# Transformer layer: two attention branches, gated merge, routed mixture of experts

A Trainium2 kernel in raw Bass, and a series of changes to it. Each change is traced through the code, then its result is given.

Raw engine programs run side by side and are ordered only by counted semaphores. SP streams the weights of `w_in` in chunks through `RAW` = 3 slots of `w_raw`; the scalar engine writes the upper part `w_hi`, the vector engine the remainder `w_lo`, and the tensor engine multiplies both with the normalised input `x_hi`, `x_lo`. Early on, one matmul of the distance table into `PS` bank 7 gives `tvec`, which goes through DRAM to become the bias of the first attention branch, while the pool engine prepares the second branch with `mask_b`. After the gated merge and output projection, logits over 16 column blocks feed `routing`. A loop over pairs of expert items then gathers rows, runs the gated expert and adds results into `h` through `combine` on the tensor engine and `add_parts` on the vector engine.

## The inputs

The reference program's inputs, by name, type and shape:

~~~text
x: float32 [1, 512, 2048]
norm1_g: float32 [1, 2048]
w_in: float32 [1, 2048, 8704]
q_norm_a: float32 [1, 128]
k_norm_a: float32 [1, 128]
sink_a: float32 [1, 8]
q_norm_b: float32 [1, 128]
k_norm_b: float32 [1, 128]
rpb_b: float32 [1, 8, 15, 31]
w_up_a: float32 [1, 1024, 2048]
w_up_b: float32 [1, 1024, 2048]
w_out: float32 [1, 2048, 2048]
rel_bias_table: float32 [32, 8]
norm2_g: float32 [1, 2048]
w_router_group: float32 [1, 2048, 4]
b_router_group: float32 [1, 4]
w_router_expert: float32 [1, 2048, 32]
b_router_expert: float32 [1, 32]
w_gate: float32 [1, 32, 2048, 512]
w_up: float32 [1, 32, 2048, 512]
w_down: float32 [1, 32, 512, 2048]
~~~

## The kernel

This version passes the check below. Parts that the changes do not touch are left out, as marked.

~~~python
from contextlib import ExitStack
import numpy as np
import concourse.bass as bass
from concourse import mybir
F32 = mybir.dt.float32
F32R = mybir.dt.float32r
U32 = mybir.dt.uint32
I32 = mybir.dt.int32
ALU = mybir.AluOpType
ACT = mybir.ActivationFunctionType
AX = mybir.AxisListType.X
ds = bass.ds
P = 128
D = 2048
S = 512
KT = D // P
NT = S // P
HD = 128
A_HEADS, A_KV, A_GROUP = 8, 2, 4
B_HEADS = 8
HEADS = A_HEADS + B_HEADS
BUCKETS, WINDOW, MAXDIST = 32, 128, 128
GRID_W, ROWS = 64, S // 64
NB_ROWS, NB_COLS = 8, 16
QC = GRID_W // NT
KC = 2 * QC
B_START = [min(max(QC * b - NB_COLS // 2, 0), GRID_W - KC) for b in range(NT)]
B_KIND = [(QC * b - B_START[b]) // 8 for b in range(NT)]
A_WIDTH, A_KVW, B_WIDTH = A_HEADS * HD, A_KV * HD, B_HEADS * HD
COL_QA = 0
COL_KA = A_WIDTH
COL_VA = COL_KA + A_KVW
COL_QB = COL_VA + A_KVW
COL_KB = COL_QB + B_WIDTH
COL_VB = COL_KB + B_WIDTH
COL_GA = COL_VB + B_WIDTH
COL_GB = COL_GA + D
GROUPS, PER_GROUP, EXPERTS, F = 4, 8, 32, 512
LOG = GROUPS + EXPERTS
EPS = 1e-6
NEG = -1e30
SLOTS = 64
MORE = S // SLOTS - 1
XTRA = 2 * S // SLOTS
ITEMS = EXPERTS + XTRA + 1
RPB_W = 2 * NB_COLS - 1 + 2 * NB_COLS
RAW, SPLIT = 3, 2
CH_A = 0
CH_B = CH_A + 2 * (A_KV * 2 + A_HEADS)
CH_M = CH_B + 6 * B_HEADS
CH_O = CH_M + 6 * KT
CH_END = CH_O + NT * 8
def a_keys(b):
    return (P if b == 0 else 0), (2 * P if b == NT - 1 else 3 * P)
class Chain:
    def __init__(self, eng, sem):
        self.eng, self.sem, self.base, self.n = eng, sem, 0, 0
    def link(self, ins):
        self.n += 1
        ins.then_inc(self.sem, 1)
        return ins
    def wait(self, back=0):
        self.eng.wait_ge(self.sem, self.base + (self.n - back))
    def do(self, ins):
        self.link(ins)
        self.wait()
    def loop(self, i, first, per):
        self.start, self.per, self.rounds = self.base + self.n, per, None
        self.base, self.n = (i - first) * per + self.start, 0
    def done(self, rounds):
        assert self.n == self.per, (self.n, self.per)
        self.base, self.n = 0, self.start + rounds * self.per
def bc(ap, n):
    return bass.AP(ap.tensor, ap.offset, [list(x) for x in ap.ap] + [[0, n]])
def wide_of(ap, n):
    return bass.AP(ap.tensor, ap.offset, [list(ap.ap[0]), [0, n]])
def rep(ap, n):
    a = [list(x) for x in ap.ap]
    return bass.AP(ap.tensor, ap.offset, a[:1] + [[0, n]] + a[1:])
def build(nc, x, norm1_g, w_in, q_norm_a, k_norm_a, sink_a, q_norm_b, k_norm_b, rpb_pad, w_up_a, w_up_b,
# ... lines 81 to 84 left out
    with ctx:
        at = [0]
        def sb(name, shape, dt, offset):
            size = 4 * int(np.prod(shape[1:]))
            at[0] = offset + size
            return nc.alloc_sbuf_tensor_at(name, shape, dt, offset=offset)
        def sem(name):
            return ctx.enter_context(nc.semaphore(name))
        K = 1024
# ... lines 94 to 193 left out
        PS = ctx.enter_context(nc.psum_tensor("PS", [P, 8, S], F32))
# ... lines 195 to 222 left out
        def settle(eng, passed):
            eng.sem_inc(passed, 1)
# ... lines 225 to 233 left out
        def _(sp):
            for t in range(NT):
                sp.dma_start(xt[:, t, :], x_v[:, t, :]).then_inc(s_x[t], 16)
                if t == 0:
                    sp.dma_start(gb[:], bass.AP(norm1_g.tensor, 0, [[0, P], [1, D]])).then_inc(s_row, 16)
                    sp.dma_start(mats[:], c_mats).then_inc(s_const, 16)
            def chunk(n, src):
                if not isinstance(n, int) or n >= RAW:
                    sp.wait_ge(s_wlo, n - (RAW - 1))
                    if not isinstance(n, int):
                        settle(sp, s_sp_passed)
                slot = chunk.slot % RAW
                chunk.slot += 1
                k = src.shape[1]
                sp.dma_start(w_raw[:, slot, :].rearrange("p (k c) -> p k c", k=k), src).then_inc(s_raw[slot], 16)
            chunk.slot = 0
            for n in range(RAW):
                chunk(n, win[:, 8 * (n % 2):8 * (n % 2) + 8, ds((COL_KA, COL_VA)[n // 2], P)])
            def bias_a_by_distance():
                sp.wait_ge(s_tv, 1)
                sp.dma_start(tvec_d, tvec[:]).then_inc(s_tvd, 16)
                sp.wait_ge(s_tvd, 16)
                sp.dma_start(bias_d, bass.AP(tvec_d.tensor, P - 1, [[S, A_HEADS], [-1, P], [1, 3 * P]])).then_inc(s_tvd, 16)
                sp.dma_start(mask_b[:], c_maskb).then_inc(s_maskb, 16)
            def bias_a(hh):
                if hh:
                    sp.wait_ge(s_negm, hh)
                else:
                    sp.wait_ge(s_tvd, 32)
                sp.dma_start(bias[:, 0:2, :].rearrange("p a b -> p (a b)")[:, 0:3 * P], bias_d[hh]).then_inc(s_bias, 16)
            def bias_b(h_):
                if not isinstance(h_, int):
                    sp.wait_ge(s_bias_ready, h_)
                    settle(sp, s_sp_passed)
                sp.dma_start(wide[:].rearrange("p k c -> p (k c)"),
                             wide_d[ds(h_, 1), :, :].rearrange("o p c -> (o p) c")).then_inc(s_wide_in, 16)
            def spread(h_, r):
                sp.dma_start(wide_d[h_].rearrange("(i r) (k c) -> r k i c", r=ROWS, k=ROWS)[r],
                             bass.AP(rpb_pad.tensor, (h_ * (2 * NB_ROWS - 1) + NB_ROWS - 1 - r) * RPB_W + NB_COLS - 1,
                                     [[RPB_W, ROWS], [-1, QC], [1, 3 * QC]])).then_inc(s_wide, 16)
            n = 0
            for g in range(A_KV):
                cols = [COL_KA + HD * g, COL_VA + HD * g] + [COL_QA + HD * (A_GROUP * g + a) for a in range(A_GROUP)]
                for i, c in enumerate(cols):
                    for f in range(2):
                        if n >= RAW:
                            chunk(n, win[:, 8 * f:8 * f + 8, ds(c, P)])
                        if n == 5:
                            bias_a_by_distance()
                        if n >= 9 and (n - 9) % 12 in (0, 2, 4, 6):
                            bias_a(A_GROUP * ((n - 9) // 12) + (n - 9) % 12 // 2)
                        for i_ in range(3 * n, min(3 * n + 3, B_HEADS * ROWS)):
                            spread(i_ // ROWS, i_ % ROWS)
                        n += 1
            assert n == CH_B
            sp.wait_ge(s_wide, 16 * B_HEADS * ROWS)
            def b_head(h_, first):
                for i, c in enumerate((COL_QB, COL_KB, COL_VB)):
                    for f in range(2):
                        chunk(h_ * 6 + (CH_B + 2 * i + f), win[:, 8 * f:8 * f + 8, ds(h_ * HD + c, P)])
                        if first and f == 1 and i < 2:
                            bias_a(A_HEADS - 2 + i)
                        if i == 1 and f == 1:
                            bias_b(h_)
            b_head(0, True)
            with sp.Fori(1, B_HEADS) as h_:
                b_head(h_, False)
# ... lines 301 to 311 left out
            wd_v = w_down.rearrange("l e (j p c) n -> p (l e) j c n", j=2, p=P)
            def load_gate(e, c, odd):
                sp.dma_start((wg_s, wg_odd)[odd][:, 4 * c:4 * c + 4, :],
                             wg_v[:, ds(e, 1), 4 * c:4 * c + 4, :].rearrange("p o k f -> p (o k) f")).then_inc(s_wg[odd][c], 16)
            def load_up(e, c):
                sp.dma_start(wu_s[:, 4 * c:4 * c + 4, :], wu_v[:, ds(e, 1), 4 * c:4 * c + 4, :].rearrange("p o k f -> p (o k) f")).then_inc(s_wu[c], 16)
            def load_down(e, c):
                sp.dma_start(wd_s[:, c, :], wd_v[:, ds(e, 1), c // 2, c % 2, :].rearrange("p o n -> p (o n)")).then_inc(s_wd[c], 16)
# ... lines 320 to 369 left out
            item_loads(EXPERTS - 1, EXPERTS - 1)
            sp.wait_ge(s_r2, 1)
            extra_pairs = sp.value_load(nitem[0:1, 1:2], min_val=0, max_val=XTRA // 2)
            with sp.If(extra_pairs > 0):
# ... lines 374 to 378 left out
            for t in range(NT):
                sp.wait_ge(s_added, items * 8 + (2 * t + 4))
                settle(sp, s_sp_passed)
                sp.dma_start(out_v[:, t, :], h[:, t, :]).then_inc(s_out, 16)
            sp.wait_ge(s_out, 16 * NT)
        @block.gpsimd
        def _(pool):
            pool.memset(eps[:, 0:1], EPS).then_inc(s_eps, 1)
            pool.memset(eps[:, 1:2], EPS * HD).then_inc(s_eps, 1)
            gp = pool
            gp.dma_start(onehot[:], c_onehot).then_inc(s_oh, 16)
            gp.dma_start(mask_a[:], c_maska).then_inc(s_oh, 16)
            gp.dma_start(small["table"][0:BUCKETS, :], rel_bias_table).then_inc(s_oh, 16)
            for i, (qn, kk) in enumerate(((q_norm_a, k_norm_a), (q_norm_b, k_norm_b))):
                gp.dma_start(gq[:, i:i + 1], qn.rearrange("l d -> d l"), allow_slow_non_contiguous=True).then_inc(s_cst2, 16)
                gp.dma_start(gk[:, i:i + 1], kk.rearrange("l d -> d l"), allow_slow_non_contiguous=True).then_inc(s_cst2, 16)
            gp.dma_start(sink[:], bass.AP(sink_a.tensor, 0, [[0, P], [1, A_HEADS]])).then_inc(s_cst2, 16)
            gp.dma_start(g2m[:], norm2_g.rearrange("l (p k) -> (l p) k", p=P)).then_inc(s_wrg, 16)
            gp.dma_start(g2c[:], norm2_g.rearrange("l (k p) -> (l p) k", p=P), allow_slow_non_contiguous=True).then_inc(s_wrg, 16)
            gp.dma_start(rb[:, 0:GROUPS], bass.AP(b_router_group.tensor, 0, [[0, P], [1, GROUPS]])).then_inc(s_wrg, 16)
            gp.dma_start(rb[:, GROUPS:LOG], bass.AP(b_router_expert.tensor, 0, [[0, P], [1, EXPERTS]])).then_inc(s_wrg, 16)
            gp.dma_start(ramp4[:], c_ramp[:, 0:16]).then_inc(s_wrg, 16)
            pool.wait_ge(s_maskb, 16)
            with pool.Fori(0, B_HEADS) as h_:
                pool.wait_ge(s_wide_in, h_ * 16 + 16)
# ... lines 404 to 411 left out
            gp.dma_start(rt["iota"][:], c_ramp[:, 160:160 + SLOTS]).then_inc(s_idx, 16)
            gp.dma_start(rt["ent"][:].rearrange("p a b -> p (a b)"), c_entry).then_inc(s_idx, 16)
            pool.wait_ge(s_chunk, CH_END)
            gp.dma_start(token[:], c_tokens).then_inc(s_tok, 16)
# ... lines 416 to 433 left out
        def grid(ap, kind):
            return ap if kind == 0 else ap.rearrange("p (r c) -> p r c", r=ROWS)
        def tokens(buf, kind):
            return buf[:] if kind == 0 else buf[:].rearrange("p (c r) -> p r c", r=ROWS)
        def o_view(buf, hh, kind):
            v = buf[:, ds(hh, 1), :]
            if kind == 0:
                return v.rearrange("p o c -> p (o c)")
            return v.rearrange("p o (r c) -> p (o c) r", r=ROWS)
        def o_psum(kind):
            return PS[:, 6, :] if kind == 0 else PS[:, 6, :].rearrange("p (c r) -> p c r", r=ROWS)
        @block.scalar
        def _(act):
            own = Chain(act, s_act)
            act_fn = nc.scalar.activation
            act.wait_ge(s_eps, 2)
            act_fn(es[:, 0:1], eps[:, 0:1], ACT.Sqrt, bias=eps[:, 0:1])
            def x_rms(t):
                act.wait_ge(s_x[t], 16)
                own.do(act_fn(junk[:], xt[:, t, :], ACT.Square, accum_out=ssx[:, t:t + 1]))
                act_fn(rsx[:, t:t + 1], ssx[:, t:t + 1], ACT.Sqrt, bias=eps[:, 0:1], scale=1.0 / D).then_inc(s_xsq, 1)
            def x_upper(t):
                for G in range(4 * t, 4 * t + 4):
                    kk = G % 4
                    act.wait_ge(s_xtr, G + 1)
                    act_fn(x_hi[:, 4 * kk:4 * kk + 4, t * P:t * P + P],
                           PS[:, G % 8, :].rearrange("p (k c) -> p k c", k=4), ACT.Copy).then_inc(s_xhi, 1)
            def split(n, python_n):
                r, b = python_n % RAW, python_n % SPLIT
                act.wait_ge(s_raw[r], (n - r) // RAW * 16 + 16 if isinstance(n, int) else split.raw(n, r))
                if not isinstance(n, int) or n >= SPLIT:
                    act.wait_ge(s_chunk, n - (SPLIT - 1))
                act_fn(w_hi[:, b, :], w_raw[:, r, :], ACT.Copy).then_inc(s_whi, 1)
            def q_tile(hh, bank, kind, need, vtr, first=False):
                act.wait_ge(s_chunk, need)
                if not first:
                    act.wait_ge(s_sc, hh)
                act_fn(tokens(q_hi, kind), grid(PS[:, bank, :], kind), ACT.Copy,
                       scale=gq[:, kind:kind + 1]).then_inc(s_qhi, 1)
                act.wait_ge(s_vtr, vtr)
                if not first:
                    act.wait_ge(s_qsum, hh)
                act_fn(tokens(sq, kind), grid(PS[:, bank, :], kind), ACT.Square).then_inc(s_sqq, 1)
            def q_root(hh, kind, first=False):
                act.wait_ge(s_qsum, hh + 1)
                if not first:
                    act.wait_ge(s_rq, hh)
                col = PS[:, 7 if kind == 0 else 4, 0:4]
                act_fn(rqs[:], col, ACT.Sqrt, bias=eps[:, 1:2]).then_inc(s_rqs, 1)
            def k_tile(kv, hh, bank, kind, need, first=False):
                act.wait_ge(s_chunk, need)
                if not first:
                    act.wait_ge(s_klo, kv)
                    act.wait_ge(s_qsum, hh)
                act_fn(kn[:], PS[:, bank, :], ACT.Copy, scale=gk[:, kind:kind + 1]).then_inc(s_kg, 1)
                act_fn(sq[:], PS[:, bank, :], ACT.Square).then_inc(s_sqk, 1)
            def k_root(kv, bank, p_used):
                act.wait_ge(s_ksum, kv + 1)
                if p_used is not None:
                    act.wait_ge(s_ptr, p_used)
                act_fn(rk[:], PS[:, bank, :], ACT.Sqrt, bias=eps[:, 0:1], scale=1.0 / HD).then_inc(s_rks, 1)
            def k_split(kv, kind, sc_used):
                act.wait_ge(s_kn, kv + 1)
                if sc_used is not None:
                    act.wait_ge(s_sc, sc_used)
                act_fn(tokens(k_hi, kind), grid(kn[:], kind), ACT.Copy).then_inc(s_khi, 1)
            def v_tile(kv, kind, bank, need):
                act.wait_ge(s_chunk, need)
                act.wait_ge(s_ksum, kv + 1)
                act_fn(tokens(vt, kind), grid(PS[:, bank, :], kind), ACT.Copy).then_inc(s_vt, 1)
            def v_copy(kv, src, pv_used):
                act.wait_ge(s_vtr, kv + 1)
                if pv_used is not None:
                    act.wait_ge(s_pv, pv_used)
                n = src.shape[1]
                act_fn(v_t[:, 0:n // P, :].rearrange("p a b -> p (a b)"), src, ACT.Copy).then_inc(s_vtc, 1)
            def exps(hh, kind, bias_col):
                act.wait_ge(s_negm, hh + 1)
                for b in range(NT):
                    lo, hi = a_keys(b) if kind == 0 else (0, 2 * P)
                    ins = act_fn(prob[:, b, lo:hi], prob[:, b, lo:hi], ACT.Exp, bias=negm[:, b:b + 1],
                                 accum_out=den[:, b:b + 1])
                    if kind or b < NT - 1:
                        ins.then_inc(s_exp, 1)
                if kind == 0:
                    act_fn(es[:], negm[:], ACT.Exp, bias=bias_col).then_inc(s_exp, 1)
            def p_copy(hh, kind, first=False):
                act.wait_ge(s_ptr, hh + 1)
# ... lines 522 to 530 left out
            def o_split(hh, kind):
                act.wait_ge(s_pv, hh + 1)
                act_fn(o_view(o_hi, hh, kind), o_psum(kind), ACT.Copy).then_inc(s_ohi, 1)
# ... lines 534 to 650 left out
            def merged_split(j):
                act.wait_ge(s_mg, j + 1)
                act_fn(m_hi[:, j, :], m_raw[:, j, :], ACT.Copy).then_inc(s_mhi, 1)
# ... lines 654 to 656 left out
            def h_squares(nn):
                for t in range(NT):
                    act.wait_ge(s_h, 4 * nn + t + 1)
                    if nn or t:
                        act.wait_ge(s_sqh, 4 * nn + t)
                    act_fn(PS[:, 6, :], h[:, t, nn * S:nn * S + S], ACT.Square,
                           accum_out=ssh[:, 4 * t + nn:4 * t + nn + 1]).then_inc(s_sqh, 1)
            def h_copy(k):
                act.wait_ge(s_htr, k + 1)
                if k >= 2:
                    act.wait_ge(s_lg, k - 1)
                act_fn((h_t, h_t2)[k % 2][:], PS[:, 4 + k % 2, :], ACT.Copy).then_inc(s_htc, 1)
            for nn in range(NT):
                for c in range(8):
                    n = CH_O + 8 * nn + c
                    if n + 1 < CH_END:
                        split(n + 1, n + 1)
                    if nn == 0 and c < 7:
                        merged_split(2 * c + 2)
                        merged_split(2 * c + 3)
                    if nn and c == 0:
                        h_squares(nn - 1)
                    if nn and 2 <= c < 6:
                        h_copy(4 * (nn - 1) + c - 2)
            h_squares(NT - 1)
            for k in range(4 * NT - 4, 4 * NT):
                if k == 4 * NT - 1:
                    act.wait_ge(s_M, 1)
                    act_fn(rhs_[:], ssum[:], ACT.Sqrt, bias=eps[:, 0:1], scale=1.0 / D).then_inc(s_rh, 1)
                h_copy(k)
            act.wait_ge(s_M, 2)
            act_fn(rt["eg"][:], rt["gd"][:], ACT.Exp).then_inc(s_lgc, 1)
            act.wait_ge(s_M, 4)
            act_fn(rt["e2"][:], rt["e2"][:], ACT.Exp).then_inc(s_lgc, 1)
            act.wait_ge(s_r1, 1)
            items = act.value_load(nitem[0:1, 0:1], min_val=EXPERTS, max_val=EXPERTS + XTRA)
            act.wait_ge(s_nreg, 1)
            def rows_scaled(i, first):
                act.wait_ge(s_gath, i * 16 + 16)
                act_fn(xg[:], xg[:], ACT.Copy, scale=tab[0:SLOTS, 2, ds(i, 1)]).then_inc(s_xs, 1)
            rows_scaled(0, True)
            with act.Fori(0, items) as i:
                rows_scaled(i + 1, False)
# ... lines 700 to 703 left out
                act_fn(y_hi[:], PS[:, 4:6, :].rearrange("p a b -> p (a b)"), ACT.Copy,
                       scale=tab[:, 1, ds(i, 1)]).then_inc(s_yhi, 1)
        def routing(dve, own, V):
            R = {k: v for k, v in rt.items()}
            a = {k: v[:] for k, v in rt.items()}
            tt, ts, stt = V.tensor_tensor, V.tensor_scalar, V.scalar_tensor_tensor
            def top(sc, best, ramp, sel, n, tmp_score, tmp_max):
                own.do(V.reduce_max(best, sc, AX))
                own.do(tt(tmp_score, sc, bc(best, n), ALU.subtract))
                own.do(stt(out=tmp_score, in0=tmp_score, scalar=0.0, in1=ramp, op0=ALU.is_equal, op1=ALU.mult))
                own.do(V.reduce_max(tmp_max, tmp_score, AX))
                own.do(tt(sel, tmp_score, bc(tmp_max, n), ALU.is_equal))
            for name in ("nb", "xa", "xb"):
                own.link(V.memset(R[name][:, 0:16], 0.0))
            own.link(V.memset(R["before"][:, 0, :], 0.0))
            dve.wait_ge(s_sqh, 16)
            V.reduce_sum(ssum[:], ssh[:].rearrange("p (t n) -> p t n", t=NT), AX).then_inc(s_M, 1)
            dve.wait_ge(s_rh, 1)
            own.do(V.reciprocal(rh[:], rhs_[:]))
            dve.wait_ge(s_idx, 48)
            own.do(V.tensor_copy(R["ent"][:, 2, :].rearrange("p (k t) -> p k t", k=2), rep(rh[:], 2)))
            own.link(ts(a["twos"], a["iota"][:, 0:XTRA // 2], 2.0, None, ALU.mult))
            own.do(ts(a["steps"], a["iota"][:, 1:MORE + 1], float(SLOTS), None, ALU.mult))
            dve.wait_ge(s_lg, 4 * NT)
            for t in range(NT):
                own.link(stt(out=R["L"][:, t, :], in0=PS[:, 7, t * LOG:t * LOG + LOG], scalar=rh[:, t:t + 1], in1=rb[:],
                             op0=ALU.mult, op1=ALU.add))
            own.wait()
            g = R["L"][:, :, 0:GROUPS]
            e = R["L"][:, :, GROUPS:LOG].rearrange("p t (g e) -> p t g e", g=GROUPS)
            ramp4v = ramp4[:].rearrange("p (t g) -> p t g", t=NT)
            own.do(V.reduce_max(a["gm"], g, AX))
            tt(a["gd"], g, bc(a["gm"], 4), ALU.subtract).then_inc(s_M, 1)
            dve.wait_ge(s_M, 2)
            own.do(stt(out=a["gs"], in0=a["gd"], scalar=0.0, in1=ramp4v, op0=ALU.is_equal, op1=ALU.mult))
            own.do(V.reduce_max(a["gx"], a["gs"], AX))
# ... lines 740 to 751 left out
            dve.sem_inc(s_M, 1)
            tt(a["e2"], a["v2"], a["v1"], ALU.subtract).then_inc(s_M, 1)
            M = a["M12"].rearrange("p k t e -> p (k t) e")
            prf = a["pr"].rearrange("p k t e -> p (k t) e")
# ... lines 756 to 764 left out
            own.do(V.tensor_copy(R["ent"][:, 1, :], a["w12"].rearrange("p k t -> p (k t)")))
            dve.wait_ge(s_pos, 2)
            counts, ranks = PS[:, 1, 128:160], PS[:, 1, 0:128]
            own.do(tt(a["over"], bc(counts, MORE), rep(a["steps"], EXPERTS), ALU.is_gt))
# ... lines 769 to 814 left out
            own.do(ts(a["eidf"], a["eidf"], float(EXPERTS - 1), None, ALU.min))
            V.tensor_copy(eid[:], a["eidf"]).then_inc(s_r2, 1)
        @block.vector
        def _(dve):
            own = Chain(dve, s_dve)
            V = nc.vector
            def x_scale(t):
                dve.wait_ge(s_xsq, t + 1)
                if t == 0:
                    dve.wait_ge(s_row, 16)
                own.do(V.reciprocal(rx[:, t:t + 1], rsx[:, t:t + 1]))
                V.scalar_tensor_tensor(out=xt[:, t, :], in0=xt[:, t, :], scalar=rx[:, t:t + 1], in1=gb[:],
                                       op0=ALU.mult, op1=ALU.mult).then_inc(s_xn, 1)
            def x_lower(t):
                for G in range(4 * t, 4 * t + 4):
                    kk = G % 4
                    dve.wait_ge(s_xhi, G + 1)
                    hi = x_hi[:, 4 * kk:4 * kk + 4, t * P:t * P + P].bitcast(F32)
                    V.tensor_tensor(x_lo[:, 4 * kk:4 * kk + 4, t * P:t * P + P],
                                    PS[:, G % 8, :].rearrange("p (k c) -> p k c", k=4), hi, ALU.subtract).then_inc(s_xlo, 1)
            def split(n, python_n):
                r, b = python_n % RAW, python_n % SPLIT
                dve.wait_ge(s_whi, n + 1)
                V.tensor_tensor(w_lo[:, b, :], w_raw[:, r, :], w_hi[:, b, :].bitcast(F32), ALU.subtract).then_inc(s_wlo, 1)
            def q_tile(hh, bank, kind):
                dve.wait_ge(s_qhi, hh + 1)
                dve.wait_ge(s_sqq, hh + 1)
                V.scalar_tensor_tensor(out=tokens(q_lo, kind), in0=grid(PS[:, bank, :], kind),
                                       scalar=gq[:, kind:kind + 1], in1=tokens(q_hi, kind).bitcast(F32), op0=ALU.mult, op1=ALU.subtract).then_inc(s_qlo, 1)
# ... lines 844 to 869 left out
            def normalise(hh, kind):
                dve.wait_ge(s_exp, (hh + 1) * 4)
                if kind == 0:
                    own.do(V.tensor_tensor(den[:], den[:], es[:], ALU.add))
                own.do(V.reciprocal(rden[:], den[:]))
                for b in range(NT):
                    lo, hi = a_keys(b) if kind == 0 else (0, 2 * P)
                    ins = V.tensor_scalar(prob[:, b, lo:hi], prob[:, b, lo:hi], rden[:, b:b + 1], None, ALU.mult)
                    ins.then_inc(s_p, 1)
            def k_norm(kv):
                dve.wait_ge(s_rks, kv + 1)
                own.do(V.reciprocal(rk[:], rk[:]))
                V.tensor_tensor(kn[:], kn[:], rk[:], ALU.mult).then_inc(s_kn, 1)
            def k_split(kv, kind):
                dve.wait_ge(s_khi, kv + 1)
                V.tensor_tensor(tokens(k_lo, kind), grid(kn[:], kind), tokens(k_hi, kind).bitcast(F32),
                                ALU.subtract).then_inc(s_klo, 1)
            def o_split(hh, kind):
                dve.wait_ge(s_ohi, hh + 1)
                V.tensor_tensor(o_view(o_lo, hh, kind), o_psum(kind), o_view(o_hi, hh, kind).bitcast(F32),
                                ALU.subtract).then_inc(s_olo, 1)
            x_scale(0)
            x_scale(1)
            x_lower(0)
            x_scale(2)
            x_lower(1)
            x_scale(3)
            x_lower(2)
            split(0, 0)
            x_lower(3)
            for g in range(A_KV):
                for s in range(12):
                    split(12 * g + s + 1, 12 * g + s + 1)
                    last = A_GROUP * g - 1
                    if g == 0 and s == 0:
                        dve.wait_ge(s_pos, 1)
                        V.tensor_tensor(tvec[:], PS[0:A_HEADS, 7, :], mask_a[:], ALU.add).then_inc(s_tv, 1)
                    if s == 0 and g:
                        q_tile(last, 1, 0)
                    if s == 1 and g:
                        o_split(last - 1, 0)
                        softmax(last, 0, sink[:, last:last + 1])
                        normalise(last, 0)
                    if s == 3:
                        if g:
                            o_split(last, 0)
                        k_norm(g)
                    if s == 4:
                        k_split(g, 0)
# ... lines 919 to 956 left out
            def merge_b(j):
                dve.wait_ge(s_sgb, j + 1)
                dve.wait_ge(s_ta, j + 1)
                dve.wait_ge(s_chunk, j * 6 + (CH_M + 6))
                own.do(V.tensor_tensor(sig_b[:], sig_b[:], PS[:, 6, :], ALU.mult))
                out_ap = m_raw[:, j, :] if isinstance(j, int) else m_raw[:, ds(j, 1), :].rearrange("p o c -> p (o c)")
                V.tensor_tensor(out_ap, t_a[:], sig_b[:], ALU.add).then_inc(s_mg, 1)
            def m_steps(j, first):
                hh, kv = HEADS, A_KV + B_HEADS
# ... lines 966 to 987 left out
            def merged_split(j):
                dve.wait_ge(s_mhi, j + 1)
                V.tensor_tensor(m_lo[:, j, :], m_raw[:, j, :], m_hi[:, j, :].bitcast(F32), ALU.subtract).then_inc(s_mlo, 1)
# ... lines 991 to 993 left out
            def h_add(nn):
                dve.wait_ge(s_xres, 32 * (nn + 1))
                dve.wait_ge(s_chunk, CH_O + 8 * nn + 8)
                for t in range(NT):
                    hv = h[:, t, nn * S:nn * S + S]
                    V.tensor_tensor(hv, PS[:, t, :], x_part(t), ALU.add).then_inc(s_h, 1)
            def x_part(t):
                return x_res[:, t, :] if t < 3 else x_last[:]
# ... lines 1002 to 1019 left out
            g2b = bc(g2m[:], SLOTS)
            def x_copy(i):
                dve.wait_ge(s_xt2, i + 1)
                V.tensor_tensor(xT[:], PS[:, 2:4, :].rearrange("p a (k s) -> p (a k) s", s=SLOTS), g2b,
                                ALU.mult).then_inc(s_xTc, 1)
            def add_parts(i, parts):
                for r in parts:
                    t, m, bank = r // 2, r % 2, (2, 6)[r % 2]
                    dve.wait_ge(s_comb, i * 8 + (r + 1))
                    hv = h[:, t, :].rearrange("p (f m c) -> p m f c", f=2, m=2)[:, m]
                    V.tensor_tensor(hv, hv, PS[:, bank:bank + 2, :], ALU.add).then_inc(s_added, 1)
            dve.wait_ge(s_tok, 16)
            dve.wait_ge(s_r2, 1)
            V.tensor_scalar(y_hi[:].rearrange("p (a b) -> p a b", a=2), rep(token[:], 2), 0.0, None, ALU.mult)
            V.tensor_scalar(y_lo[:].rearrange("p (a b) -> p a b", a=2), rep(token[:], 2), 0.0, None, ALU.mult)
            V.tensor_scalar(place[:], token[:], 0.0, None, ALU.mult).then_inc(s_ylo, 1)
            dve.sem_inc(s_added, 2)
            dve.wait_ge(s_hd, 16 * NT)
            x_copy(0)
            with dve.Fori(0, items) as i:
                own.loop(i, 0, 2)
                add_parts(i, range(6))
                dve.wait_ge(s_sgm, i + 1)
                own.do(V.tensor_tensor(t1[:], sg[:], PS[:, 0, 0:F // 2], ALU.mult))
                V.tensor_tensor(hs[:], t1[:], PS[:, 1, 0:F // 2], ALU.mult).then_inc(s_hs, 1)
# ... lines 1045 to 1052 left out
                V.scalar_tensor_tensor(out=y_lo[:], in0=PS[:, 4:6, :].rearrange("p a b -> p (a b)"), scalar=cur[:, 1:2],
                                       in1=y_hi[:].bitcast(F32), op0=ALU.mult, op1=ALU.subtract).then_inc(s_ylo, 1)
            add_parts(items, range(8))
        @block.tensor
        def _(pe):
            mm = nc.tensor.matmul
            pe.wait_ge(s_const, 16)
            for G in range(16):
                t, kk = G // 4, G % 4
                if kk == 0:
                    pe.wait_ge(s_xn, t + 1)
                if G >= 8:
                    pe.wait_ge(s_xlo, G - 7)
                for q in range(4):
                    k = 4 * kk + q
                    last = nc.tensor.transpose(PS[:, G % 8, q * P:q * P + P], xt[:, t, k * P:k * P + P], ident)
                last.then_inc(s_xtr, 1)
            def chunk(n, python_n, bank, rhs_hi, rhs_lo, k0, start, stop, transposed=None):
                pe.wait_ge(s_wlo, n + 1)
                wh = w_hi[:, python_n % SPLIT, :].rearrange("p (k c) -> p k c", k=8)
                wl = w_lo[:, python_n % SPLIT, :].rearrange("p (k c) -> p k c", k=8)
                for k in range(8):
                    if k == 4 and transposed:
                        p_transpose(*transposed)
                    mm(PS[:, bank, :], wh[:, k, :], rhs_hi[:, k0 + k, :], start=(start and k == 0), stop=False)
                    mm(PS[:, bank, :], wh[:, k, :], rhs_lo[:, k0 + k, :], start=False, stop=False)
                    last = mm(PS[:, bank, :], wl[:, k, :], rhs_hi[:, k0 + k, :], start=False, stop=(stop and k == 7))
                last.then_inc(s_chunk, 1)
            def q_sums(hh, bank, kind):
                pe.wait_ge(s_sqq, hh + 1)
                for t in range(NT):
                    last = mm(PS[:, bank, t:t + 1], sq[:, t * P:t * P + P], ones[:, 0:1], start=True, stop=True)
                last.then_inc(s_qsum, 1)
            def k_sums(kv, bank):
                pe.wait_ge(s_sqk, kv + 1)
                mm(PS[:, bank, :], ones, sq[:], start=True, stop=True).then_inc(s_ksum, 1)
            def three(o, a_hi, a_lo, b_hi, b_lo, start=True, stop=True):
                mm(o, a_hi, b_hi, start=start, stop=False)
                mm(o, a_lo, b_hi, start=False, stop=False)
                return mm(o, a_hi, b_lo, start=False, stop=stop)
# ... lines 1093 to 1133 left out
            def pv(hh, kind, kv):
                pe.wait_ge(s_ptc, hh + 1)
                pe.wait_ge(s_vtc, kv + 1)
                for b in range(NT):
                    lo, hi = a_keys(b) if kind == 0 else (0, 2 * P)
                    for c in range(lo, hi, P):
                        vi = (b - 1 + c // P) if kind == 0 else (2 * b + c // P)
                        last = mm(PS[:, 6, b * P:b * P + P], v_t[:, vi, :], p_t[:, b, c:c + P],
                                  start=(c == lo), stop=(c + P >= hi))
                last.then_inc(s_pv, 1)
            for g in range(A_KV):
                for s in range(12):
# ... lines 1146 to 1158 left out
                        elif tile > 3:
                            pe.wait_ge(s_qlo, hh0 + tile - 3)
                            pe.wait_ge(s_sqq, hh0 + tile - 3)
                    if n == 0:
                        pe.wait_ge(s_xlo, 16)
                    if s == 0:
                        transposed = (hh0 - 2, 0) if g else None
                    elif s == 2:
                        transposed = (hh0 - 1, 0) if g else None
                    else:
                        transposed = (hh0 + (s - 8) // 2, 0) if s >= 8 and s % 2 == 0 else None
                    chunk(n, n, tile % 2, x_hi, x_lo, 8 * (s % 2), s % 2 == 0, s % 2 == 1, transposed)
                    if n == 0:
                        pe.wait_ge(s_oh, 48)
                        mm(PS[0:A_HEADS, 7, :], small["table"][0:BUCKETS, :], onehot[:],
                           start=True, stop=True).then_inc(s_pos, 1)
                    if s == 0 and g:
                        pe.wait_ge(s_olo, hh0 - 2)
                        pv(hh0 - 2, 0, g - 1)
                        pe.wait_ge(s_rqs, hh0 - 1)
                        q_sums(hh0 - 1, 7, 0)
                        scores(hh0 - 1, 0, g - 1)
                    if s == 2:
                        if g:
                            pe.wait_ge(s_olo, hh0 - 1)
                            pv(hh0 - 1, 0, g - 1)
                            pe.wait_ge(s_rqs, hh0)
                        else:
                            pe.wait_ge(s_tv, 1)
                        k_sums(g, 7)
                    if s == 4:
# ... lines 1190 to 1297 left out
            def h_transpose(k):
                pe.wait_ge(s_h, 4 * (k // 4) + 4)
                if k >= 2:
                    pe.wait_ge(s_htc, k - 1)
                for t in range(NT):
                    last = nc.tensor.transpose(PS[:, 4 + k % 2, t * P:t * P + P], h[:, t, k * P:k * P + P], ident)
                last.then_inc(s_htr, 1)
            def logits(k):
                pe.wait_ge(s_htc, k + 1)
                for t in range(NT):
                    last = mm(PS[:, 7, t * LOG:t * LOG + LOG], (h_t, h_t2)[k % 2][:, t * P:t * P + P], wr[:, k, :],
                              start=(k == 0 and t == 0), stop=(k == KT - 1 and t == NT - 1))
                last.then_inc(s_lg, 1)
# ... lines 1311 to 1336 left out
            for k in range(k0, 4 * NT):
                if k + 1 < 4 * NT:
                    h_transpose(k + 1)
                logits(k)
            pe.wait_ge(s_M, 3)
            mm(PS[:, 1, 0:160], ones, rt["before"][:].rearrange("p t e -> p (t e)"), start=True, stop=False)
            mm(PS[:, 1, 0:128], upper, rt["Ms"][:].rearrange("p t e -> p (t e)"), start=False, stop=True).then_inc(s_pos, 1)
            pe.wait_ge(s_ent, 1)
            for j in range(8):
# ... lines 1346 to 1350 left out
            pe.wait_ge(s_nreg, 1)
            def x_transpose(i):
                pe.wait_ge(s_xs, i + 1)
                settle(pe, s_pe_passed)
                v = xg[:].rearrange("s (p k) -> s k p", k=KT)
                for k in range(KT):
                    o = PS[:, 2 + k // 8, (k % 8) * SLOTS:(k % 8) * SLOTS + SLOTS]
                    last = nc.tensor.transpose(o, v[:, k, :], mats[0:SLOTS, 0, 0:SLOTS])
                last.then_inc(s_xt2, 1)
            def combine(i, c):
                for r in (2 * c, 2 * c + 1):
                    t, m, bank = r // 2, r % 2, (2, 6)[r % 2]
                    pe.wait_ge(s_added, i * 8 + (r + 1))
                    for y in (y_hi, y_lo):
                        for f in range(2):
                            last = mm(PS[:, bank + f, :], place[SLOTS * f:SLOTS * f + SLOTS, t * P:t * P + P],
                                      y[SLOTS * f:SLOTS * f + SLOTS, m * S:m * S + S], start=(y is y_hi), stop=(y is y_lo))
                    last.then_inc(s_comb, 1)
            x_transpose(0)
            def item(p, odd):
                i, gate = p * 2 + odd, (wg_s, wg_odd)[odd]
                pe.wait_ge(s_xTc, i + 1)
                for c in range(4):
                    pe.wait_ge(s_wg[odd][c], p * 16 + 16)
                    pe.wait_ge(s_wu[c], i * 16 + 16)
                    for k in range(4 * c, 4 * c + 4):
                        for bank, w in ((0, gate), (1, wu_s)):
                            for f in range(2):
                                last = mm(PS[SLOTS * f:SLOTS * f + SLOTS, bank, 0:F // 2], xT[:, k, :],
                                          w[:, k, f * (F // 2):(f + 1) * (F // 2)], start=(k == 0), stop=(k == KT - 1))
                    last.then_inc(s_gu, 1)
                    if c == 0:
                        pe.wait_ge(s_ylo, i + 1)
                    combine(i, c)
                pe.wait_ge(s_hs, i + 1)
                hv = hs[:].rearrange("p (f c) -> p c f", c=2)
                for c in range(2):
                    last = nc.tensor.transpose(PS[:, 0, (2 + c) * P:(3 + c) * P], hv[:, c, :], ident)
                last.then_inc(s_hst, 1)
                pe.wait_ge(s_added, i * 8 + 9)
                x_transpose(i + 1)
                pe.wait_ge(s_hTc, i + 1)
                for c in range(4):
                    j, cc = c // 2, c % 2
                    pe.wait_ge(s_wd[c], i * 16 + 16)
                    for m in range(2):
                        for f in range(2):
                            last = mm(PS[SLOTS * f:SLOTS * f + SLOTS, 4 + m, :], hT[:, cc, SLOTS * j:SLOTS * j + SLOTS],
                                      wd_s[:, c, f * (D // 2) + m * S:f * (D // 2) + m * S + S],
                                      start=(c == 0), stop=(c == 3))
                    last.then_inc(s_dn, 1)
            with pe.Fori(0, pairs) as p:
                item(p, 0)
                item(p, 1)
            items = pairs * 2
            pe.wait_ge(s_ylo, items + 1)
            for c in range(NT):
                combine(items, c)
_INS = ['x', 'norm1_g', 'w_in', 'q_norm_a', 'k_norm_a', 'sink_a', 'q_norm_b', 'k_norm_b', 'rpb_b', 'w_up_a',
        'w_up_b', 'w_out', 'rel_bias_table', 'norm2_g', 'w_router_group', 'b_router_group',
        'w_router_expert', 'b_router_expert', 'w_gate', 'w_up', 'w_down']
def constants():
# ... lines 1413 to 1432 left out
    ramp[:, 0:16] = np.tile([4, 3, 2, 1], 4)
    ramp[:, 32:160] = np.tile(np.arange(32, 0, -1), 4)
# ... lines 1435 to 1441 left out
def kernel(**inputs):
# ... lines 1443 to 1452 left out
    for name, a in feed:
        arrays[f"in_{name}"] = a
        args.append(nc.dram_tensor(f"in_{name}", a.shape, mybir.dt.from_np(a.dtype), kind="ExternalInput").ap())
    for name, shape in (("tvec", [A_HEADS, S]), ("h", [S, D]), ("wide", [B_HEADS, P, ROWS * 3 * QC]), ("bias", [A_HEADS, P, 3 * P])):
        args.append(nc.dram_tensor(f"{name}_dram", shape, F32, kind="Internal").ap())
    args.append(nc.dram_tensor("out_0", [1, S, D], F32, kind="ExternalOutput").ap())
# ... lines 1459 to 1462 left out
~~~

## The check

Each version is built for the chip and then run in the instruction-level simulator with its race detector on. The run must end, and the outputs must be finite and agree with the reference within bounds. A version can fail by a data race (a PSUM bank conflict among them), a semaphore race, a deadlock, NaN or inf, wrong values, a read of memory that it has not written, or a refusal by the build. The simulator fills memory that was never written with NaN and refuses most reads of bytes that still belong to an earlier tile.

## Change 1, to the kernel above

~~~diff
--- before.py
+++ after.py
@@ -249,12 +249,11 @@
             chunk.slot = 0
             for n in range(RAW):
                 chunk(n, win[:, 8 * (n % 2):8 * (n % 2) + 8, ds((COL_KA, COL_VA)[n // 2], P)])
-            def bias_a_by_distance():
-                sp.wait_ge(s_tv, 1)
-                sp.dma_start(tvec_d, tvec[:]).then_inc(s_tvd, 16)
-                sp.wait_ge(s_tvd, 16)
-                sp.dma_start(bias_d, bass.AP(tvec_d.tensor, P - 1, [[S, A_HEADS], [-1, P], [1, 3 * P]])).then_inc(s_tvd, 16)
-                sp.dma_start(mask_b[:], c_maskb).then_inc(s_maskb, 16)
+            sp.wait_ge(s_tv, 1)
+            sp.dma_start(tvec_d, tvec[:]).then_inc(s_tvd, 16)
+            sp.wait_ge(s_tvd, 16)
+            sp.dma_start(bias_d, bass.AP(tvec_d.tensor, P - 1, [[S, A_HEADS], [-1, P], [1, 3 * P]])).then_inc(s_tvd, 16)
+            sp.dma_start(mask_b[:], c_maskb).then_inc(s_maskb, 16)
             def bias_a(hh):
                 if hh:
                     sp.wait_ge(s_negm, hh)
@@ -278,8 +277,6 @@
                     for f in range(2):
                         if n >= RAW:
                             chunk(n, win[:, 8 * f:8 * f + 8, ds(c, P)])
-                        if n == 5:
-                            bias_a_by_distance()
                         if n >= 9 and (n - 9) % 12 in (0, 2, 4, 6):
                             bias_a(A_GROUP * ((n - 9) // 12) + (n - 9) % 12 // 2)
                         for i_ in range(3 * n, min(3 * n + 3, B_HEADS * ROWS)):
@@ -897,6 +894,8 @@
             x_lower(2)
             split(0, 0)
             x_lower(3)
+            dve.wait_ge(s_pos, 1)
+            V.tensor_tensor(tvec[:], PS[0:A_HEADS, 7, :], mask_a[:], ALU.add).then_inc(s_tv, 1)
             for g in range(A_KV):
                 for s in range(12):
                     split(12 * g + s + 1, 12 * g + s + 1)
~~~

The change makes SP wait on `s_tv` and issue the `tvec`, `bias_d` and `mask_b` transfers right after the first three chunks, and adds a `tvec` add on the vector engine ahead of the loop, keeping the one inside. Two things are to be checked: whether each write of `tvec` is ordered against the DMA reading it, and whether each read of `PS` bank 7 precedes `k_sums`.

The add ahead of the loop follows `dve.wait_ge(s_pos, 1)`, writes `tvec` and raises `s_tv` to 1, on which SP starts `sp.dma_start(tvec_d, tvec[:])`. That write is ordered before the transfer. At `g == 0 and s == 0` the kept add writes all of `tvec` again. Ahead of it stand `split(1, 1)`, which waits for `s_whi` at 2, and a wait for `s_pos` at 1, a count reached before the first add began. The vector engine waits for neither `s_tv` nor `s_tvd` here, and the Trainium skill's page on VectorE says that the drain between its instructions is no data-visibility fence. The second write is unordered against the first write, and also against the DMA's read, which begins only after that first write.

`k_sums(g, 7)` follows `pe.wait_ge(s_tv, 1)`, which the first add alone meets, and chunk 2, which waits for `s_wlo` at 3 from `split(2, 2)`, queued behind the second add.

The break is the second write of `tvec`, a data race. Both adds have equal operands, so a chip would keep the same bytes.

Verdict: it fails with a data race.

Result: the version failed with a data race.

~~~text
RaceCondition: Single-core race (core 0)
WRITE(tvec_134) without proper synchronization with prior op WRITE(tvec_134) which is DVE instruction #26, but this WRITE is only synchronized with DVE instructions through #25.
Prior Instruction I-1982 : DVE TensorTensor wait:S[s_pos]>=1 out=[dt.float32@tvec_134_set:[[512, 8], [1, 512]]] in=[dt.float32@PS_set+3584:[[4096, 8], [1, 512]], dt.float32@mask_a_133_set:[[512, 8], [1, 512]]] op=AluOpType.add  update:S[s_tv]++1
Current Instruction I-1986 : DVE TensorTensor wait:S[s_pos]>=1 out=[dt.float32@tvec_134_set:[[512, 8], [1, 512]]] in=[dt.float32@PS_set+3584:[[4096, 8], [1, 512]], dt.float32@mask_a_133_set:[[512, 8], [1, 512]]] op=AluOpType.add  update:S[s_tv]++1
~~~

## Change 2, to the kernel above

~~~diff
--- before.py
+++ after.py
@@ -249,12 +249,11 @@
             chunk.slot = 0
             for n in range(RAW):
                 chunk(n, win[:, 8 * (n % 2):8 * (n % 2) + 8, ds((COL_KA, COL_VA)[n // 2], P)])
-            def bias_a_by_distance():
-                sp.wait_ge(s_tv, 1)
-                sp.dma_start(tvec_d, tvec[:]).then_inc(s_tvd, 16)
-                sp.wait_ge(s_tvd, 16)
-                sp.dma_start(bias_d, bass.AP(tvec_d.tensor, P - 1, [[S, A_HEADS], [-1, P], [1, 3 * P]])).then_inc(s_tvd, 16)
-                sp.dma_start(mask_b[:], c_maskb).then_inc(s_maskb, 16)
+            sp.wait_ge(s_tv, 1)
+            sp.dma_start(tvec_d, tvec[:]).then_inc(s_tvd, 16)
+            sp.wait_ge(s_tvd, 16)
+            sp.dma_start(bias_d, bass.AP(tvec_d.tensor, P - 1, [[S, A_HEADS], [-1, P], [1, 3 * P]])).then_inc(s_tvd, 16)
+            sp.dma_start(mask_b[:], c_maskb).then_inc(s_maskb, 16)
             def bias_a(hh):
                 if hh:
                     sp.wait_ge(s_negm, hh)
@@ -278,8 +277,6 @@
                     for f in range(2):
                         if n >= RAW:
                             chunk(n, win[:, 8 * f:8 * f + 8, ds(c, P)])
-                        if n == 5:
-                            bias_a_by_distance()
                         if n >= 9 and (n - 9) % 12 in (0, 2, 4, 6):
                             bias_a(A_GROUP * ((n - 9) // 12) + (n - 9) % 12 // 2)
                         for i_ in range(3 * n, min(3 * n + 3, B_HEADS * ROWS)):
@@ -1379,17 +1376,23 @@
                                 last = mm(PS[SLOTS * f:SLOTS * f + SLOTS, bank, 0:F // 2], xT[:, k, :],
                                           w[:, k, f * (F // 2):(f + 1) * (F // 2)], start=(k == 0), stop=(k == KT - 1))
                     last.then_inc(s_gu, 1)
-                    if c == 0:
-                        pe.wait_ge(s_ylo, i + 1)
-                    combine(i, c)
+                    if not odd:
+                        if c == 0:
+                            pe.wait_ge(s_ylo, i + 1)
+                        combine(p, c)
+                if odd:
+                    pe.wait_ge(s_added, p * 8 + 9)
+                    x_transpose(i + 1)
                 pe.wait_ge(s_hs, i + 1)
                 hv = hs[:].rearrange("p (f c) -> p c f", c=2)
                 for c in range(2):
                     last = nc.tensor.transpose(PS[:, 0, (2 + c) * P:(3 + c) * P], hv[:, c, :], ident)
                 last.then_inc(s_hst, 1)
-                pe.wait_ge(s_added, i * 8 + 9)
-                x_transpose(i + 1)
+                if not odd:
+                    pe.wait_ge(s_added, p * 8 + 9)
+                    x_transpose(i + 1)
                 pe.wait_ge(s_hTc, i + 1)
+                pe.wait_ge(s_ylo, i + 1)
                 for c in range(4):
                     j, cc = c // 2, c % 2
                     pe.wait_ge(s_wd[c], i * 16 + 16)
~~~

The change issues the bias DMAs before the remaining chunk loads, restricts `combine` to even items with index `p`, and reorders `x_transpose` and the `s_ylo` wait. Two things are to be checked: whether `s_tv` can be raised with only three chunks loaded, and whether `s_comb` and `s_added` still reach the counts that `add_parts` and the tensor engine wait for in every item.

SP issues chunks 0, 1 and 2 before it waits for `s_tv`. The add that raises `s_tv` stands behind `split(1, 1)`, which needs chunk 1, and a wait for `s_pos` at 1, which the tensor engine raises after chunk 0. Chunks 0 and 1 are enough, so `s_tv` rises.

Each `combine` call raises `s_comb` twice, so the four calls of item 0 bring it to 8. In item 1 `odd` is 1 and no call is issued. The vector engine opens its pass with i = 1 at `add_parts(i, range(6))`, whose first wait is for `s_comb` at 1 * 8 + 1 = 9. The product into `hs`, which takes `s_hs` from 1 to 2, stands behind those six adds.

The tensor engine, still in item 1, stops at `pe.wait_ge(s_hs, i + 1)` for 2. The ninth increment of `s_comb` belongs to `combine(1, 0)` in item 2, behind that wait. Each engine waits for the other: a deadlock. Item 0's results would also go unadded, but the machine stops first.

Verdict: it deadlocks.

Result: the version deadlocked.

~~~text
DeadlockException: Deadlock detected!
simulate(): machine quiescent with 10 timeline(s) still parked — deadlock:
  Core 0: PE waits for DVE, DVE waits for PE.
  The program has branches, so an instruction said to be still to come may never run.
  Core 0: PE is stuck at I-6167 (Matmult, kernel.py:1389): s_hs (Sem208) is 1 and must be >= 2. DVE I-2882 (TensorTensor, kernel.py:1041) adds 1 on each pass of its loop, and DVE is stuck in that loop at I-2852.
  Core 0: DVE is stuck at I-2852 (TensorTensor, kernel.py:1027): s_comb (Sem213) is 8 and must be >= 9. PE I-5916 (Matmult, kernel.py:1363) adds 1 on each pass of its loop, and PE is stuck in that loop at I-6167; 15 more instructions would add to it.
[cut]
~~~

## Change 3, to the kernel above

~~~diff
--- before.py
+++ after.py
@@ -249,12 +249,11 @@
             chunk.slot = 0
             for n in range(RAW):
                 chunk(n, win[:, 8 * (n % 2):8 * (n % 2) + 8, ds((COL_KA, COL_VA)[n // 2], P)])
-            def bias_a_by_distance():
-                sp.wait_ge(s_tv, 1)
-                sp.dma_start(tvec_d, tvec[:]).then_inc(s_tvd, 16)
-                sp.wait_ge(s_tvd, 16)
-                sp.dma_start(bias_d, bass.AP(tvec_d.tensor, P - 1, [[S, A_HEADS], [-1, P], [1, 3 * P]])).then_inc(s_tvd, 16)
-                sp.dma_start(mask_b[:], c_maskb).then_inc(s_maskb, 16)
+            sp.wait_ge(s_tv, 1)
+            sp.dma_start(tvec_d, tvec[:]).then_inc(s_tvd, 16)
+            sp.wait_ge(s_tvd, 16)
+            sp.dma_start(bias_d, bass.AP(tvec_d.tensor, P - 1, [[S, A_HEADS], [-1, P], [1, 3 * P]])).then_inc(s_tvd, 16)
+            sp.dma_start(mask_b[:], c_maskb).then_inc(s_maskb, 16)
             def bias_a(hh):
                 if hh:
                     sp.wait_ge(s_negm, hh)
@@ -278,8 +277,6 @@
                     for f in range(2):
                         if n >= RAW:
                             chunk(n, win[:, 8 * f:8 * f + 8, ds(c, P)])
-                        if n == 5:
-                            bias_a_by_distance()
                         if n >= 9 and (n - 9) % 12 in (0, 2, 4, 6):
                             bias_a(A_GROUP * ((n - 9) // 12) + (n - 9) % 12 // 2)
                         for i_ in range(3 * n, min(3 * n + 3, B_HEADS * ROWS)):
@@ -1067,6 +1064,9 @@
                     k = 4 * kk + q
                     last = nc.tensor.transpose(PS[:, G % 8, q * P:q * P + P], xt[:, t, k * P:k * P + P], ident)
                 last.then_inc(s_xtr, 1)
+            pe.wait_ge(s_oh, 48)
+            pe.wait_ge(s_xlo, 16)
+            mm(PS[0:A_HEADS, 7, :], small["table"][0:BUCKETS, :], onehot[:], start=True, stop=True).then_inc(s_pos, 1)
             def chunk(n, python_n, bank, rhs_hi, rhs_lo, k0, start, stop, transposed=None):
                 pe.wait_ge(s_wlo, n + 1)
                 wh = w_hi[:, python_n % SPLIT, :].rearrange("p (k c) -> p k c", k=8)
~~~

The change issues the bias DMAs right after the first three chunks and adds a bias-table matmul raising `s_pos` before chunk 0, keeping the one after it. Two things are to be checked: whether `s_pos` at 1 means no matmul still writes the `PS` bank 7 rows read into `tvec`, and whether `s_pos` at 2 in `routing` means `counts` and `ranks` are complete.

The added matmul waits for `s_xlo` at 16, so the last `x_lower` has read bank 7 before rows 0 to 7 there are written and `s_pos` becomes 1. From then the vector engine, past `split(1, 1)`, may read `PS[0:A_HEADS, 7, :]` into `tvec`. The tensor engine meanwhile runs chunk 0, which asks for `s_xlo` at 16, already met, and for `s_wlo` at 1 from `split(0, 0)`, both given ahead of the add. The kept matmul then writes the same rows after a wait for `s_oh` at 48, long met. The tensor engine's wait for the add, `pe.wait_ge(s_tv, 1)`, comes later, at `s == 2`. A tensor write and a vector read thus share bank 7, partitions 0 to 31, with no order. The Trainium skill's PSUM page says that the hardware does not arbitrate this and that a colliding read returns wrong data.

`dve.wait_ge(s_pos, 2)` in `routing` used to be met by the `upper` matmul. The kept bias matmul now supplies the second increment, so `counts` and `ranks` may be read before they are written. That second fault lies phases later; the collision on bank 7 is met first.

Verdict: it fails with a data race.

Result: the version failed with a data race.

~~~text
PsumBankConflict: PSUM bank conflict (core 0): PE WRITE(PS) and the earlier DVE READ(PS) both use PSUM bank 7, partitions 0-31, and nothing orders them: the earlier instruction is DVE instruction #27 and engine PE is only synchronized with DVE instructions through #25. Two engines may not access one 2048-byte PSUM bank within the same 32-partition quadrant at the same time, reads included and whether or not their bytes overlap (here partitions 0-7 on DVE and 0-7 on PE): the bank is one single-ported RAM per partition and the hardware does not arbitrate. On trn2 the NEFF runs to completion and NRT reports TRAINIUM_NC_ERROR_TYPE_PSUM_COLLISION (NRT_EXEC_COMPLETED_WITH_ERR, code 1004), a colliding read can return corrupted data and a colliding Activation or DVE write is mostly dropped; measured for every pairing of a PE write, an Activation read or write and a DVE read or write in one block, clean across quadrants and across banks. Order the two with a semaphore wait, or put them on different banks. (neuron-cc's scheduler fences such pairs, in a pass concourse does not run; Tile serializes the accesses to each PSUM bank.)
[cut]
~~~

## Change 4, to the kernel above

~~~diff
--- before.py
+++ after.py
@@ -249,12 +249,11 @@
             chunk.slot = 0
             for n in range(RAW):
                 chunk(n, win[:, 8 * (n % 2):8 * (n % 2) + 8, ds((COL_KA, COL_VA)[n // 2], P)])
-            def bias_a_by_distance():
-                sp.wait_ge(s_tv, 1)
-                sp.dma_start(tvec_d, tvec[:]).then_inc(s_tvd, 16)
-                sp.wait_ge(s_tvd, 16)
-                sp.dma_start(bias_d, bass.AP(tvec_d.tensor, P - 1, [[S, A_HEADS], [-1, P], [1, 3 * P]])).then_inc(s_tvd, 16)
-                sp.dma_start(mask_b[:], c_maskb).then_inc(s_maskb, 16)
+            sp.wait_ge(s_tv, 1)
+            sp.dma_start(tvec_d, tvec[:]).then_inc(s_tvd, 16)
+            sp.wait_ge(s_tvd, 16)
+            sp.dma_start(bias_d, bass.AP(tvec_d.tensor, P - 1, [[S, A_HEADS], [-1, P], [1, 3 * P]])).then_inc(s_tvd, 16)
+            sp.dma_start(mask_b[:], c_maskb).then_inc(s_maskb, 16)
             def bias_a(hh):
                 if hh:
                     sp.wait_ge(s_negm, hh)
@@ -278,8 +277,6 @@
                     for f in range(2):
                         if n >= RAW:
                             chunk(n, win[:, 8 * f:8 * f + 8, ds(c, P)])
-                        if n == 5:
-                            bias_a_by_distance()
                         if n >= 9 and (n - 9) % 12 in (0, 2, 4, 6):
                             bias_a(A_GROUP * ((n - 9) // 12) + (n - 9) % 12 // 2)
                         for i_ in range(3 * n, min(3 * n + 3, B_HEADS * ROWS)):
@@ -897,13 +894,12 @@
             x_lower(2)
             split(0, 0)
             x_lower(3)
+            dve.wait_ge(s_pos, 1)
+            V.tensor_tensor(tvec[:], PS[0:A_HEADS, 7, :], mask_a[:], ALU.add).then_inc(s_tv, 1)
             for g in range(A_KV):
                 for s in range(12):
                     split(12 * g + s + 1, 12 * g + s + 1)
                     last = A_GROUP * g - 1
-                    if g == 0 and s == 0:
-                        dve.wait_ge(s_pos, 1)
-                        V.tensor_tensor(tvec[:], PS[0:A_HEADS, 7, :], mask_a[:], ALU.add).then_inc(s_tv, 1)
                     if s == 0 and g:
                         q_tile(last, 1, 0)
                     if s == 1 and g:
~~~

The change issues the bias DMAs right after the first three chunks and moves the `tvec` add on the vector engine ahead of `split(1, 1)`. Two things are to be checked: whether `s_pos` can be raised with only `split(0, 0)` and the `x_lower` calls done, and whether the bytes of `mask_b` are free once `s_tv` is raised, without the `s_wlo` waits that used to come first.

`s_pos` first rises at the bias-table matmul after chunk 0. Chunk 0 needs `s_wlo` at 1, given by `split(0, 0)`, and `s_xlo` at 16, given by four calls of `x_lower` with four increments each. The matmul needs `s_oh` at 48, from three pool DMAs of 16 that stand behind no wait. `split(1, 1)` is asked for by chunk 1, not here. The moved add gets its count and raises `s_tv`, after which SP goes on to chunk 3; `k_sums` still waits for `s_tv` before it overwrites bank 7.

`mask_b` is loaded after `s_tv`, hence after `s_xlo` at 16. That count needs `s_xhi` at 16, that one `s_xtr` at 16, and that one `s_xn` at 4, so every use of `xt`, `gb` and `junk` in the first phase is over. The former waits, up to `s_wlo` at 3 in chunk 5, added splits 1 and 2, which touch `w_raw`, `w_hi` and `w_lo`. Later chunks rewrite those three after the single load of `mask_b`, so it cannot lie in them. Both places hold.

Verdict: it passes the check.

Result: the version passed the check.

## Change 5, on top of change 4

~~~diff
--- before.py
+++ after.py
@@ -677,10 +677,9 @@
                         h_copy(4 * (nn - 1) + c - 2)
             h_squares(NT - 1)
             for k in range(4 * NT - 4, 4 * NT):
-                if k == 4 * NT - 1:
-                    act.wait_ge(s_M, 1)
-                    act_fn(rhs_[:], ssum[:], ACT.Sqrt, bias=eps[:, 0:1], scale=1.0 / D).then_inc(s_rh, 1)
                 h_copy(k)
+            act.wait_ge(s_M, 1)
+            act_fn(rhs_[:], ssum[:], ACT.Sqrt, bias=eps[:, 0:1], scale=1.0 / D).then_inc(s_rh, 1)
             act.wait_ge(s_M, 2)
             act_fn(rt["eg"][:], rt["gd"][:], ACT.Exp).then_inc(s_lgc, 1)
             act.wait_ge(s_M, 4)
@@ -894,12 +893,13 @@
             x_lower(2)
             split(0, 0)
             x_lower(3)
-            dve.wait_ge(s_pos, 1)
-            V.tensor_tensor(tvec[:], PS[0:A_HEADS, 7, :], mask_a[:], ALU.add).then_inc(s_tv, 1)
             for g in range(A_KV):
                 for s in range(12):
                     split(12 * g + s + 1, 12 * g + s + 1)
                     last = A_GROUP * g - 1
+                    if g == 0 and s == 0:
+                        dve.wait_ge(s_pos, 1)
+                        V.tensor_tensor(tvec[:], PS[0:A_HEADS, 7, :], mask_a[:], ALU.add).then_inc(s_tv, 1)
                     if s == 0 and g:
                         q_tile(last, 1, 0)
                     if s == 1 and g:
~~~

The change moves the `tvec` add back inside the vector engine's loop, after `split(1, 1)`, and places the `rhs_` root after the last `h_copy`. Two things are to be checked: whether `s_tv` can be raised while SP holds back every chunk past the first three, and whether nothing the last `h_copy` waits for depends on `s_rh`.

In the loop the add follows `split(1, 1)`, which waits for `s_whi` at 2. The scalar engine's split of chunk 1 asks for `s_raw[1]` at 16 and, as 1 is below `SPLIT`, for no `s_chunk`. `s_pos` at 1 comes after chunk 0, which asks for `s_wlo` at 1 and `s_xlo` at 16, and after `s_oh` at 48. Chunks 0 and 1 lie among the three that SP issues before its wait for `s_tv`, so the add runs, `s_tv` becomes 1 and SP continues with chunk 3.

The last `h_copy` has k = 15 and waits for `s_htr` at 16 and `s_lg` at 14. `h_transpose(15)` asks for `s_h` at 16 and `s_htc` at 14, and `logits` asks for `s_htc`. `h_squares(NT - 1)`, which precedes these copies on the scalar engine, already needs `s_h` at 16. The wait for `s_rh` is the vector engine's in `routing`, after it raised `s_M` to 1 on `s_sqh` at 16. The copies therefore finish, the root finds `s_M` at 1, and `s_rh` releases the vector engine before `s_M` at 2 is asked for.

Verdict: it passes the check.

Result: the version passed the check.
